# A change to a kernel

A Trainium2 kernel in raw Bass. Each change is traced through the code before it is run; then its result is given, and at the end why.

## The inputs

From the reference program:

~~~python
D_MODEL = 1024
BATCH = 1
SEQ = 256
DEPTH = 2
MEM_LEN = 256
EPS = 1e-6
N_EVEN = (DEPTH + 1) // 2
N_ODD = DEPTH // 2
MLSTM_HEADS = 4
MLSTM_DQK = 64
MLSTM_DV = 128
MLSTM_CHUNK = 64
GATE_SOFTCAP = 15.0
SB_HEADS = 4
SB_DH = 128
SB_BLOCK = 128
GDN_HEADS = 8
GDN_DK = 128
GDN_DV = 128
GDN_CONV = 4
GDN_CHUNK = 64
XA_HEADS = 4
XA_DH = D_MODEL // XA_HEADS
D_FF = 4 * D_MODEL
ML_QK = MLSTM_HEADS * MLSTM_DQK
ML_V = MLSTM_HEADS * MLSTM_DV
SB_W = SB_HEADS * SB_DH
AB_SIZES = (ML_QK, ML_QK, ML_V, ML_V, MLSTM_HEADS, MLSTM_HEADS, SB_W, SB_W, SB_W)
AB_IN = sum(AB_SIZES)
AB_OUT = ML_V + SB_W
GDN_QK = GDN_HEADS * GDN_DK
GDN_VW = GDN_HEADS * GDN_DV
GDN_CONV_CH = 2 * GDN_QK + GDN_VW
C_SIZES = (GDN_CONV_CH, GDN_VW, GDN_HEADS, GDN_HEADS)
C_IN = sum(C_SIZES)
HEAD_DIM = 64
ROPE_DIM = HEAD_DIM // 4
ROPE_THETA = 500000.0
N_FOX_HEADS = 8
N_DSA_HEADS = 8
N_MOBA_HEADS = D_MODEL // HEAD_DIM
DSA_KV_RANK = 128
DSA_NOPE_DIM = HEAD_DIM - ROPE_DIM
DSA_V_DIM = HEAD_DIM
def setup_inputs(seed=0):
    out = dict(first_inputs(seed))
    for name, value in second_inputs(seed + 1).items():
        if name != "x":
            out[name + "_2"] = value
    return out
def setup_inputs(seed=0):
    import zlib
    import numpy as np
    out = dict(_drawn_inputs(seed))
    spreads = {}
    factors = {'ab_b_i': 8.0,
     'ab_head_gain': 5.139,
     'c_head_gain': 6.787,
     'xa_norm': 8.0,
     'mem_norm': 8.0,
     'attn_norm_2': 5.035,
     'ffn_norm_2': 4.976,
     'final_norm_2': 2.839,
     'g_ckv_2': 8.0,
     'conv_b_2': 8.0}
    for name, (base, spread) in spreads.items():
        noise = np.random.default_rng([zlib.crc32(name.encode()), seed]).standard_normal(out[name].shape)
        drawn = base * np.exp(spread * noise) if base else spread * noise
        out[name] = jnp.asarray(drawn.astype(out[name].dtype))
    for name, factor in factors.items():
        out[name] = (out[name] * factor).astype(out[name].dtype)
    return out
~~~

## The kernel

This version passes the check below. Parts that the changes do not touch are left out, as marked.

~~~python
from contextlib import ExitStack
import numpy as np
import concourse.bass as bass
from concourse import mybir
F32 = mybir.dt.float32
F32R = mybir.dt.float32r
I32 = mybir.dt.int32
ACT = mybir.ActivationFunctionType
ALU = mybir.AluOpType
AX = mybir.AxisListType.X
P = 128
T = 256
TT = T // P
D = 1024
C = D // P
# ... lines 16 to 20 left out
RING = 6
LEAD = 3
BANKS = 4
ML_H, SB_H, GD_H, XA_H, FOX_H, DSA_H, IDX_H, MOBA_H = 4, 4, 8, 4, 8, 8, 4, 16
FF = 4096
FF2 = 2816
FF2_C = FF2 // P
TOPK = 64
LEVELS = 7
def stream_plan():
# ... lines 31 to 41 stand in the diff
    add("up0", D, 2 * FF2); add("down0", FF2, D)
    add("odd_in", D, 3 * D); add("odd_out", D, D)
    add("up1", D, 2 * FF2); add("down1", FF2, D)
    return plan
N_PANELS = sum(n for _, n in stream_plan())
FIRST = {}
for _name, _n in stream_plan():
    FIRST[_name] = FIRST.get("end", 0)
    FIRST["end"] = FIRST[_name] + _n
CONSTS = {}
# ... lines 52 to 73 left out
class Counts:
    def __init__(self, eng, sems):
        self.eng, self.sems, self.seen = eng, sems, {}
    def expect(self, name, n=1):
        self.seen[name] = self.seen.get(name, 0) + n
        return self.seen[name]
    def more(self, name, n=1):
        self.eng.wait_ge(self.sems(name), self.expect(name, n))
def build_program(nc, panels, consts_in, smalls_in, x_in, mem_in, pos_in, out):
    with ExitStack() as ctx:
# ... lines 84 to 86 left out
        def sem(name):
            if name not in sems:
                sems[name] = ctx.enter_context(nc.semaphore(name))
            return sems[name]
# ... lines 91 to 131 left out
        def pair(ap):
            return ap.rearrange("p (a b) -> p a b", b=T)
# ... lines 134 to 157 left out
        HALF = GD_H // 2
# ... lines 159 to 163 left out
        gd_row = lambda i: mixT[0:GD_H, (4 + i) % C, :]
# ... lines 165 to 193 left out
        xq, xk, xv = area(0, 8, T), area(2048, 8, T), area(4096, TT, D)
# ... lines 195 to 203 left out
        def _(sp):
            first = CONSTS["ident"][0]
            sp.dma_start(xT[:, :, :], x_in).then_inc(sem("stream_here"), 16)
            sp.dma_start(consts[:, 0:first], consts_in[:, 0:first]).then_inc(sem("smalls_here"), 16)
            sp.dma_start(angle_i[:, :], pos_in.partition_broadcast(P)).then_inc(sem("smalls_here"), 16)
            sp.dma_start(smalls[:, :], smalls_in).then_inc(sem("smalls_here"), 16)
            for s in range(RING):
                if s == 3:
                    sp.dma_start(consts[:, first:], consts_in[:, first:]).then_inc(sem("consts_here"), 16)
# ... lines 213 to 242 left out
        def _(pe):
# ... lines 244 to 270 left out
            def project(who, freed_by, src, k_chunks, m_tiles, need=None, skip=(), then=None, after=None):
                for m0 in range(0, m_tiles, 2):
                    o = bank(who, freed_by)
                    for m in range(m0, m0 + 2):
                        half, k = o[:, (m - m0) * T:(m - m0 + 1) * T], 0
                        while k < k_chunks:
                            n, b0 = divmod(state["block"], PANEL)
                            s, blocks = n % RING, min(PANEL - b0, k_chunks - k)
                            state["block"] += blocks
                            if m in skip:
                                pe.wait_ge(sem("lo_made"), 2 * n + 2)
                                state["used"] += 1
                                k += blocks
                                continue
                            arriving = need and m == 0
                            if b0 == 0 and not arriving:
                                pe.wait_ge(sem("hi_made"), n + 1)
                            for i in range(2):
                                for b in range(b0, b0 + blocks):
                                    kk, cols = k + b - b0, slice(b * P, (b + 1) * P)
                                    last = kk == k_chunks - 1
                                    if i == 0:
                                        if arriving:
                                            need(kk)
                                            low_ready(n, b)
                                        mm(half, ring_hi[:, s, cols], src[0][:, kk, :], kk == 0, False)
                                        mm(half, ring_hi[:, s, cols], src[1][:, kk, :], False, False)
                                    if i == 1 and not arriving:
                                        low_ready(n, b)
                                    if i == (0 if arriving else 1):
                                        state["used"] += b == PANEL - 1
                                        full = last and (m == m0 + 1 or m + 1 in skip)
                                        mm(half, ring_lo[:, s, cols], src[0][:, kk, :], False, last,
                                           who if full else None)
                            k += blocks
                    if then and m0 == 0:
                        then()
                    if after:
                        after(m0 // 2)
            def project_tokens(who, freed_by, src, n_banks):
                for p in range(n_banks):
                    o = bank(who, freed_by)
                    n = state["block"] // PANEL
                    state["block"] += 2 * PANEL
                    s = n % RING
                    hi, lo = (r[:, s:s + 2, :].rearrange("p m (k c) -> p m k c", c=P) for r in (ring_hi, ring_lo))
                    pe.wait_ge(sem("hi_made"), n + 2)
                    for t in range(TT):
                        half = o[:, t * T:(t + 1) * T]
                        ts = slice(t * P, (t + 1) * P)
                        for k in range(C):
                            mm(half, src[0][:, k, ts], hi[:, :, k, :], k == 0, False)
                            mm(half, src[1][:, k, ts], hi[:, :, k, :], False, False)
                        if t == 0:
                            pe.wait_ge(sem("lo_made"), 2 * (n + 2))
                        for k in range(C):
                            end = t == TT - 1 and k == C - 1
                            state["used"] += 2 if end else 0
                            mm(half, src[0][:, k, ts], lo[:, :, k, :], False, k == C - 1, who if end else None)
# ... lines 330 to 332 left out
            def norm_sums(added=0):
                o = bank("act", "norm_used")
                chunks = ([0, 1] if added else []) + list(range(2 * added, C))
                for k in chunks:
                    if k == 0 and added:
                        told.more("squares_added")
                    elif k % 2 == 0:
                        told.more("squared")
                    mm(o[:, 0:T], ones, sq[:, k, :], k == 0, k == chunks[-1], "act" if k == chunks[-1] else None)
            def pairs_of(name):
                def need(k):
                    if k % 2 == 0:
                        told.more(name)
                return need
            x_parts, mix_parts = (x_hi, x_lo), (mix_hi, mix_lo)
            def softmax_heads(heads, scores, values):
                at = {}
                for s in range(heads + 3):
                    if s < heads:
                        scores(s, bank("dve", "smax"))
                    if 2 <= s < heads + 2:
                        h = s - 2
                        o = bank("act", "act_out")
                        at[h] = told.seen["act_out"]
# ... lines 357 to 363 left out
                        pe.wait_ge(sem("act_out"), at[h])
# ... lines 365 to 371 left out
            def out_project():
                project("dve", "resid", mix_parts, C, 8, need=pairs_of("mix_parts"))
            def attend(name, pairs, keys, values, bias=None):
                at = {}
                feats = told.seen.get("mix_lo", 0)
                for s in range(pairs + 4):
# ... lines 378 to 388 left out
                    if 2 <= s < pairs + 2:
# ... lines 390 to 395 left out
                        at[s - 2] = told.seen["act_out"]
                    if 3 <= s < pairs + 3:
                        p = s - 3
                        pe.wait_ge(sem("act_out"), at[p])
# ... lines 400 to 405 left out
                            mm(a, pt[:, P:T], v[0], True, False)
                            mm(a, pt[:, T:T + P], v[1], False, True, "dve" if i else None)
                    if s >= 4:
                        p = s - 4
                        pe.wait_ge(sem("head_scaled"), told.seen["head_scaled"] - min(1, pairs + 3 - s))
                        head_cols[name, p] = state["act"] % BANKS
                        o = bank("act", "mix_lo")
                        for t in range(TT):
                            flip(o[:, t * P:(t + 1) * P], pair_out[p % 2][:, t * P:(t + 1) * P], "act" if t else None)
# ... lines 415 to 428 stand in the diff
                            mm(o[:, t * T:(t + 1) * T], xq[:, 2 * h + c, t * P:(t + 1) * P], xk[:, 2 * h + c, :],
                               c == 0, c == 1, "dve" if t and c else None)
                def values(h):
                    return [(c * T, lambda k, c=c: xv[:, k, h * T + c * P:h * T + (c + 1) * P])
                            for c in range(2)]
                softmax_heads(XA_H, scores, values)
                out_project()
            def mlp(l):
                hidden_from[f"w1_{l}"] = state["dve"] % BANKS
                project("dve", "hidden", x_parts, C, FF // P, need=pairs_of("stream_parts"),
                        then=lambda: norm_sums(added=4))
                at = told.seen["hidden"] - FF // P // 2
                project("dve", "resid", (h_hi, h_lo), FF // P, C,
                        need=lambda k: pe.wait_ge(sem("hidden"), at + k // 2 + 1) if k % 2 == 0 else None)
            def ffn(l):
                hidden_from[f"up{l}"] = state["dve"] % BANKS
                project("dve", "ff_hidden", x_parts, C, 2 * FF2_C, need=pairs_of("stream_parts"),
                        then=lambda: norm_sums(added=4))
                at = told.seen["ff_hidden"] - FF2_C
                project("dve", "resid", (f_hi, f_lo), FF2_C, C,
                        need=lambda k: pe.wait_ge(sem("ff_hidden"), at + k + 1))
# ... lines 450 to 453 left out
            norm_sums()
# ... lines 455 to 459 left out
            project("act", "act_out", x_parts, C, 8, need=pairs_of("normed"), then=gates_ab)
            project_tokens("act", "act_out", x_parts, 2)
# ... lines 462 to 493 left out
            def mlstm_products(s):
                if s in (2, 3):
                    project_tokens("act", "act_out", x_parts, 1)
                else:
                    project("act", "act_out", x_parts, C, 2)
            sb_at = told.seen["act_out"]
            mlstm_products(0)
            pe.wait_ge(sem("act_out"), sb_at)
            pe.wait_ge(sem("consts_here"), 16)
            for s in range(SB_H + 2):
                if s == 1:
                    norm_sums()
# ... lines 506 to 513 left out
            pe.wait_ge(sem("act_out"), told.seen["act_out"])
# ... lines 515 to 517 left out
                flip(o[:, 4 * t:4 * t + 4], ab_rows[0:ML_H, 0, t * P:(t + 1) * P], "dve" if t == 1 else None)
            ml_rows(0)
            for s in range(ML_H + 1):
                if s + 1 < ML_H:
                    ml_rows(s + 1)
                if s < ML_H:
                    ml_scores(s)
                if s:
                    ml_out(s - 1)
            def mlstm_norms(i):
# ... lines 528 to 534 stand in the diff
            mlp(0)
            norm_sums(added=3)
            def gates_c():
                o = bank("dve", "gate_sums")
                w_ba = small("w_ba").rearrange("p (k c) -> p k c", k=C)
                narrow(o[0:GD_H, 0:T], w_ba, sq, 0, 8)
                narrow(o[0:GD_H, T:2 * T], w_ba, sq, 8, 16, who="dve")
            def head_norm():
                told.more("squared")
                mm(bank("act", "norm_used"), ones, qk_sq[state["head"] % 2], True, True, "act")
                state["head"] += 1
            project("dve", "conv", x_parts, C, 24, need=pairs_of("normed"), then=gates_c,
                    after=lambda i: head_norm() if i >= 7 else None)
# ... lines 548 to 556 left out
            project("act", "gate", x_parts, C, 8, after=with_gates)
            told.more("qk", GD_H)
            for half in range(2):
                for s in range(HALF + 1):
                    if s < HALF:
                        h = half * HALF + s
                        mm(bank("dve", "gb"), sel[0:GD_H, h, :], mixT[0:GD_H, 4:6, :], True, True, "dve")
# ... lines 564 to 578 left out
                for k in range(LEVELS):
                    y_at = {}
                    for g in range(2):
                        told.more("b_ready")
                        if k == 0:
# ... lines 584 to 586 left out
                            t_at[g] = told.seen["t_ready"]
                        else:
# ... lines 589 to 592 left out
                            y_at[g] = told.seen["y_ready"]
                    for g in range(2 if k else 0):
# ... lines 595 to 605 left out
                        t_at[g] = told.seen["t_ready"]
                pe.wait_ge(sem("t_ready"), told.seen["t_ready"])
                at = {}
                for hh in range(HALF):
# ... lines 610 to 612 left out
                    at[hh] = told.seen["act_out"]
                for hh in range(HALF):
                    pe.wait_ge(sem("act_out"), at[hh])
                    o = bank("act", "act_out")
                    mm(o[:, 0:P], gd_kd[:, 2 * hh, :], gd_y[:, 2 * hh, :], True, True, "act")
                    at[hh] = told.seen["act_out"]
                for hh in range(HALF):
                    pe.wait_ge(sem("act_out"), at[hh])
                    o = bank("act", "act_out")
                    mm(o[:, 0:P], gd_tt[:, 2 * hh + 1, :], gd_vb[:, 2 * hh + 1, :], True, False)
                    mm(o[:, 0:P], gd_y[:, 2 * hh + 1, :], gd_b[:, 2 * hh, :], False, True, "act")
                    at[hh] = told.seen["act_out"]
                for hh in range(HALF):
                    h = half * HALF + hh
                    pe.wait_ge(sem("act_out"), at[hh])
                    o = bank("act", "osq")
                    mm(o[:, 0:P], gd_y[:, 2 * hh, :], gd_attn[:, 2 * hh, :], True, True)
                    mm(o[:, P:2 * P], gd_b[:, 2 * hh + 1, :], gd_attn[:, 2 * hh + 1, :], True, False)
                    mm(o[:, P:2 * P], gd_b[:, 2 * hh, :], qkv4[:, 0, h, P:2 * P], False, True, "act")
                for g in range(2):
# ... lines 633 to 639 stand in the diff
            norm_sums(added=3)
            norm_sums()
            def gates_even():
                o = bank("dve", "gate_sums")
                w_fi = small("w_fi").rearrange("p (k c) -> p k c", k=C)
                narrow(o[0:FOX_H, 0:T], w_fi, sq, 0, 8)
                for t in range(TT):
                    for k in range(C):
                        mm(o[:, T + 4 * t:T + 4 * t + 4], sq[:, k, t * P:(t + 1) * P], w_fi[:, k, 8:12], k == 0,
                           k == C - 1, "dve" if t and k == C - 1 else None)
            project("act", "act_out", x_parts, C, 4, need=pairs_of("normed"), then=gates_even)
            rope_from = told.seen["act_out"]
            project("act", "act_out", x_parts, C, 2, skip=(1,))
            ckv_at = told.seen["act_out"]
# ... lines 654 to 656 left out
            pe.wait_ge(sem("act_out"), ckv_at)
            mm(bank("act", "norm_used")[:, 0:T], ones, sq[:, 0, :], True, True, "act")
            project("act", "act_out", x_parts, C, 4)
            dq_at = told.seen["act_out"]
            pe.wait_ge(sem("roped"), told.seen["roped"])
# ... lines 662 to 677 left out
            project("act", "act_out", x_parts, C, 8)
            project_tokens("act", "act_out", x_parts, 2)
            rotate(ev[:, EV_DQ:EV_DQ + 2, :], dq_at)
            rotate(ev[:, EV_DQ + 2:EV_DQ + 4, :], dq_at)
            pe.wait_ge(sem("act_out"), told.seen["act_out"])
# ... lines 683 to 690 left out
            pe.wait_ge(sem("roped"), told.seen["roped"])
            pe.wait_ge(sem("dsa_keys"), told.seen["dsa_keys"])
# ... lines 693 to 697 left out
            project("dve", "moba_qk", x_parts, C, 16, need=pairs_of("stream_parts"),
                    then=lambda: norm_sums(added=4))
            for n in range(8):
                rotate((mo_q if n < 4 else mo_k)[:, 2 * (n % 4):2 * (n % 4) + 2, :], n + 1, "moba_qk")
                if n % 2:
                    project_tokens("act", "act_out", x_parts, 1)
            pe.wait_ge(sem("roped"), told.seen["roped"])
            pe.wait_ge(sem("act_out"), told.seen["act_out"])
# ... lines 706 to 710 left out
            norm_sums(added=3)
        @block.scalar
        def _(act):
            told = Counts(act, sem)
            state = {"n": 0, "norm": 0, "split": 0}
            said, last = {}, []
            def tell(ins, name):
                said[name] = said.get(name, 0) + 1
                ins.then_inc(sem(name), 1)
                last[:] = [name]
# ... lines 721 to 726 left out
            def reach(stage, i=0):
                while state["split"] <= min(FIRST[stage] + i + LEAD, N_PANELS - 1):
                    n = state["split"]
                    state["split"] += 1
                    act.wait_ge(panel_here[n % RING], 16 * (n // RING + 1))
                    tell(act.activation(ring_hi[:, n % RING, :], ring[:, n % RING, :], ACT.Copy), "hi_made")
            def take():
                n = state["n"]
                state["n"] += 1
                settle()
                act.wait_ge(sem("act_full"), n + 1)
                return ps_act[:, n % BANKS, :]
            def copy_out(dst, scale=1.0, name="act_out", cols=2 * T, func=ACT.Copy):
                src = take()[:, 0:cols]
                if len(dst.shape) == 3:
                    src = src.rearrange("p (a b) -> p a b", b=dst.shape[2])
                tell(act.activation(dst, src, func, scale=scale), name)
            def squares(stage, k, added=0):
                for c in range(0, C, 2):
                    reach(stage, -(-(c + 2) * k // PANEL) - 1)
                    told.more("resid")
                    tell(act.activation(sq[:, c:c + 2, :], xT[:, c:c + 2, :], ACT.Square),
                         "to_add" if c < 2 * added else "squared")
            def log_exp():
                act.preload_act_table_set("natural_log_exp_and_others")
            def rsqrt(cols, mean):
                log_exp()
                o = take()
                r = rstd[:, state["norm"] % 2, 0:cols]
                state["norm"] += 1
                step(act.activation(r, o[:, 0:cols], ACT.Ln, bias=eps, scale=mean))
                tell(act.activation(r, r, ACT.Exp, scale=-0.5), "rstd")
            def softmax_heads(heads, drain):
                for s in range(heads + 3):
# ... lines 761 to 766 left out
                    if 2 <= s < heads + 2:
                        copy_out(probs_t[(s - 2) % 2], cols=2 * T)
                    if s >= 3:
                        drain(s - 3)
            def attend(pairs, chunk):
                for s in range(pairs + 4):
# ... lines 773 to 779 left out
                        tell(ins, "pair_exp")
                    if 2 <= s < pairs + 2:
                        for i in range(2):
                            copy_out(pair_pt[(s - 2) % 2][:, i, :], cols=T + P)
                    if s >= 4:
                        tell(act.activation(mix_hi[:, chunk + s - 4, :], take()[:, 0:T], ACT.Copy), "mix_hi")
            def values_out(dst):
                tell(act.activation(dst, take().rearrange("p (t h d) -> p t h d", t=2, d=64), ACT.Copy), "act_out")
            def logs(dst, src):
                log_exp()
# ... lines 790 to 808 stand in the diff
            def hidden_bank():
                n = state["hidden"]
                state["hidden"] += 1
                return ps_dve[:, n % BANKS, :]
            def mlp(l):
                state["hidden"] = hidden_from[f"w1_{l}"]
                reach(f"w1_{l}", 1)
                rsqrt(T, 1.0 / D)
                for m in range(0, FF // P, 2):
                    reach(f"w1_{l}", m + 1)
# ... lines 819 to 822 left out
                    tell(act.activation(h_hi[:, m:m + 2, :], pair(o), ACT.Copy), "hidden_hi")
                squares(f"w2_{l}", FF // P, 3)
            def ffn(l):
                state["hidden"] = hidden_from[f"up{l}"]
                reach(f"up{l}", 1)
                rsqrt(T, 1.0 / D)
                for m in range(FF2_C):
                    reach(f"up{l}", 2 * m + 1)
# ... lines 831 to 840 left out
            reach("ab_in", -1)
            rsqrt(T, 1.0 / D)
# ... lines 843 to 848 left out
            for p, (dst, scale) in enumerate(drains):
                reach("ab_in", 2 * p + 1)
                copy_out(dst, scale=scale)
            reach("ab_in", 13)
            copy_out(ml_q)
            r = lambda i: ab_rows[0:ML_H, i, :]
            told.more("gate_sums")
            act.activation(r(3), r(3), ACT.Tanh, scale=1.0 / 15)
# ... lines 857 to 862 left out
            drains = [(ml_q, {}), (ml_k, {"scale": 64 ** -0.5})]
            drains += [(ml_v[:, :, p * T:(p + 1) * T], {}) for p in range(2)]
            drains += [(ml_gate[:, 2 * p:2 * p + 2, :], {}) for p in range(2)]
            for s in range(SB_H + 2):
                reach("ab_in", min(13 + 2 * s, 23))
                if s == 1:
                    rsqrt(T, 1.0 / D)
                if s >= 2:
                    copy_out(mixT[:, ML_H + s - 2, :], cols=T, name="mix_out")
                if s < SB_H:
                    o = pair(take())
# ... lines 874 to 879 left out
                if s <= SB_H:
                    reach("ab_in", 15 + 2 * s)
                    copy_out(drains[s + 1][0], **drains[s + 1][1])
            settle()
            tell(act.activation(ml_gate, ml_gate, ACT.Sigmoid), "ml_gate")
            log_exp()
            told.more("cols")
            for h in range(ML_H):
                told.more("ml_d")
                for j in range(2):
                    ins = act.activation(ml_w[h % 2][:, j, :], ml_d[h % 2][:, j, :], ACT.Exp,
                                         bias=ab_cols[:, 4 * j + h:4 * j + h + 1])
                tell(ins, "ml_w")
            reach("xk0", 0)
# ... lines 894 to 904 stand in the diff
            reach("c_in")
            rsqrt(T, 1.0 / D)
            r = gd_row
            reach("c_in", 2)
            told.more("gate_sums")
            act.activation(r(1), r(2), ACT.Sigmoid)
            act.activation(r(5)[:, 0:1], small("c_a_log", GD_H), ACT.Exp)
            reach("c_in", 4)
            settle()
# ... lines 914 to 920 left out
            for p in range(8):
                reach("c_in", 2 * p + 1)
# ... lines 923 to 925 left out
            for h in range(GD_H):
# ... lines 927 to 931 left out
                reach("c_in", 2 * (h + 7) + 1)
                if h >= 5:
                    p = h - 5
                    copy_out(gate[:, 2 * p:2 * p + 2, :], name="gate")
                if h >= 2:
                    told.more("qk")
                rsqrt(2 * T, 1.0)
            reach("c_in", 31)
            copy_out(gate[:, 6:8, :], name="gate")
            reach("xk1", 0)
# ... lines 942 to 945 left out
            for half in range(2):
                for s in range(HALF + 1):
                    if s < HALF:
# ... lines 949 to 955 left out
                        tell(act.activation(gd_kc[h % 2], gd_cols[:, 0, h:h + 1], ACT.Exp, scale=-1.0,
                                       bias=gd_gb[h % 2][:, 0, P - 1:P]), "decays")
                    if s:
                        hh, h = s - 1, half * HALF + s - 1
                        act.wait_ge(sem("decays"), h + 1)
                        o = take()
                        for j, (dst, scale) in enumerate((
# ... lines 963 to 965 left out
                            ins = act.activation(dst, o[:, j * P:(j + 1) * P], ACT.Copy, scale=scale)
# ... lines 967 to 971 left out
                for k in range(1, LEVELS):
                    for g in range(2):
                        copy_out(gd_y[:, 4 * g:4 * g + 4, :], name="y_ready")
                for hh in range(HALF):
                    o = take()
                    act.activation(gd_y[:, 2 * hh, :], o[:, 0:P], ACT.Copy)
                    tell(act.activation(gd_y[:, 2 * hh + 1, :], o[:, P:2 * P], ACT.Copy, scale=-1.0), "act_out")
                for j in range(2):
                    for hh in range(HALF):
                        copy_out(gd_b[:, 2 * hh + j, :], cols=P)
                for hh in range(HALF):
                    h = half * HALF + hh
                    o = take()
                    act.activation(qkv4[:, 2, h, :], o[:, 0:T], ACT.Copy)
                    tell(act.activation(sq[:, 4 + hh, :], o[:, 0:T], ACT.Square), "osq")
                if half:
# ... lines 988 to 994 stand in the diff
            reach("even_in")
            rsqrt(T, 1.0 / D)
            for c in range(0, C, 2):
                told.more("renewed", 2)
                tell(act.activation(sq[:, c:c + 2, :], xT[:, c:c + 2, :], ACT.Square), "squared")
            rsqrt(T, 1.0 / D)
            r = lambda i: ev_rows[0:FOX_H, i, :]
            reach("even_in", 2)
            told.more("gate_sums")
            tell(logs(r(2), r(1)), "gate_logs")
            reach("even_in", 1)
            copy_out(ev[:, 0:2, :])
            reach("even_in", 3)
            copy_out(ev[:, 2:4, :])
            reach("even_in", 5)
            o = take()
            act.activation(sq[:, 0, :], o[:, 0:T], ACT.Square)
            tell(act.activation(ev[:, EV_CKV, :], o[:, 0:T], ACT.Copy), "act_out")
            rsqrt(T, 1.0 / P)
            for p in range(2):
                reach("even_in", 2 * p + 7)
                copy_out(ev[:, EV_DQ + 2 * p:EV_DQ + 2 * p + 2, :], scale=0.125)
            reach("even_in", 10)
            for i in range(4):
                if i >= 2:
                    told.more("idx_used")
                copy_out(idx_r[i % 2], name="idx_relu", func=ACT.Relu)
            for k in range(2):
                copy_out(dv[:, 8 * k:8 * k + 8, 0:64])
            for p in range(2):
                reach("even_in", 2 * p + 11)
                copy_out(ev[:, EV_FQ + 2 * p:EV_FQ + 2 * p + 2, :], scale=0.125)
            for p in range(2):
                reach("even_in", 2 * p + 15)
                copy_out(ev[:, EV_FK + 2 * p:EV_FK + 2 * p + 2, :])
            for p in range(2):
                reach("even_in", 2 * p + 19)
                values_out(fv[:, :, 0:64].rearrange("p (t h) d -> p t h d", t=2)[:, :, 4 * p:4 * p + 4, :])
            tell(act.activation(sel_r, const("sel"), ACT.Copy), "sel_ready")
            reach("even_out")
# ... lines 1035 to 1038 left out
            reach("odd_in", 1)
            rsqrt(T, 1.0 / D)
            told.more("norm_columns", TT)
            for p in range(4):
                reach("odd_in", 2 * p + 17)
                o = pair(take())
                for t in range(TT):
                    ins = act.activation(mo_v[:, 16 * t + 4 * p:16 * t + 4 * p + 4, 0:64],
                                         o[:, t, :].rearrange("p (h d) -> p h d", d=64), ACT.Copy,
                                         scale=mo_norm[:, t:t + 1])
                tell(ins, "act_out")
            reach("odd_out")
# ... lines 1051 to 1053 left out
            rsqrt(T, 1.0 / D)
        @block.vector
        def _(dve):
            told = Counts(dve, sem)
            state = {"n": 0, "norm": 0}
            said, last = {}, []
            def tell(ins, name):
                said[name] = said.get(name, 0) + 1
                ins.then_inc(sem(name), 1)
                last[:] = [name]
# ... lines 1064 to 1069 left out
            def take():
                n = state["n"]
                state["n"] += 1
                settle()
                dve.wait_ge(sem("dve_full"), n + 1)
                return ps_dve[:, n % BANKS, :]
            def factors(cols, mean=1.0 / D):
                n = norm_banks[state["norm"]]
                f = rstd[:, state["norm"] % 2, 0:cols]
                m = ps_act[:, n % BANKS, 0:cols]
                state["norm"] += 1
                settle()
                told.more("rstd")
                step(dve.scalar_tensor_tensor(m, m, EPS / mean, f, ALU.add, ALU.mult))
                step(dve.scalar_tensor_tensor(m, m, -0.5 * mean, f, ALU.mult, ALU.mult))
                tell(dve.scalar_tensor_tensor(f, m, 1.5, f, ALU.add, ALU.mult), "norm_used")
                settle()
                return f
            def spread(ap, n):
                return ap.rearrange("p (a b) -> p a b", a=1).broadcast_to((ap.shape[0], n, ap.shape[1]))
            def renorm(x, gain, name, f=None):
                if f is None:
                    f = factors(T)
# ... lines 1093 to 1099 left out
            def norm(gain, x_free=None):
                f = factors(T)
                def whole(c0):
                    for c in range(c0, c0 + 2):
                        ins = dve.scalar_tensor_tensor(sq[:, c, :], xT[:, c, :], gain[:, c:c + 1], f, ALU.mult,
                                                       ALU.mult)
                    tell(ins, "dve_step")
                if x_free:
                    for c in range(0, C, 2):
                        whole(c)
                    told.more(*x_free)
                for c in range(0, C, 2):
                    if not x_free:
                        whole(c)
                    in_parts(x_hi, x_lo, sq, slice(c, c + 2), "normed")
            def residual(gain=None, add=0):
                def add_squares(c):
                    told.more("to_add")
                    if c:
                        settle()
                        tell(dve.tensor_tensor(sq[:, 0:2, :], sq[:, 0:2, :], sq[:, c:c + 2, :], ALU.add),
                             "squares_added" if c == 2 * add - 2 else "dve_step")
                for c in range(0, C, 2):
                    if c >= 4 and c - 4 < 2 * add:
                        add_squares(c - 4)
                    o = pair(take())
                    tell(dve.tensor_tensor(xT[:, c:c + 2, :], xT[:, c:c + 2, :], o, ALU.add), "resid")
                    if gain is None:
                        continue
                    settle()
                    for i in (c, c + 1):
                        ins = dve.tensor_scalar(x_hi[:, i, :], xT[:, i, :], gain[:, i:i + 1], None, ALU.mult)
                    step(ins)
                    for i in (c, c + 1):
                        ins = dve.scalar_tensor_tensor(x_lo[:, i, :], xT[:, i, :], gain[:, i:i + 1],
                                                       plain(x_hi[:, i, :]), ALU.mult, ALU.subtract)
                    tell(ins, "stream_parts")
                for c in range(C - 4, 2 * add, 2):
                    add_squares(c)
# ... lines 1139 to 1149 left out
            def attend(name, pairs, mask, chunk):
                for s in range(pairs + 5):
                    if s < pairs:
                        b, m = pair_scores[s % 3], pair_max[s % 3]
                        for i in range(2):
                            o = take()
# ... lines 1156 to 1169 left out
                    if 3 <= s < pairs + 3:
                        p = s - 3
                        o = take()[:, 0:260].rearrange("p (a b) -> p a b", b=65)
# ... lines 1173 to 1177 left out
            def softmax_heads(heads, mask):
                for s in range(heads + 1):
                    if s < heads:
                        o = take()
# ... lines 1182 to 1193 left out
                                                    rowsum[h % 3][:, 2 + t:3 + t], None, ALU.mult)
                        tell(ins, "pnorm")
            def rope(raw):
                o = pair(take())
                dve.tensor_tensor(rope_tmp, o, spread(sinT[:, :], 2), ALU.mult)
                step(dve.tensor_tensor(raw, raw, spread(cosT[:, :], 2), ALU.mult))
                tell(dve.tensor_tensor(raw, raw, rope_tmp, ALU.add), "roped")
            def causal_mask(name):
                return pair(const(name))
# ... lines 1203 to 1209 stand in the diff
            def mlp(l):
                f = spread(factors(T), 2)
                assert state["n"] % BANKS == hidden_from[f"w1_{l}"]
                for m in range(0, FF // P, 2):
                    o = pair(take())
                    tell(dve.scalar_tensor_tensor(o, o, 0.0, f, ALU.max, ALU.mult), "relu")
                    cs = slice(m, m + 2)
                    told.more("hidden_hi")
                    tell(dve.tensor_tensor(h_lo[:, cs, :], o, plain(h_hi[:, cs, :]), ALU.subtract), "hidden")
                residual(add=3)
            def ffn(l, gain, add):
                f = spread(factors(T), 2)
# ... lines 1222 to 1224 left out
                for m in range(FF2_C):
                    y = ff_y[m % 4]
                    o = pair(take())
# ... lines 1228 to 1238 left out
                residual(gain, add)
# ... lines 1240 to 1261 left out
            norm(small("mix_norm")[:, 0:C])
            r = lambda i: ab_rows[0:ML_H, i, :]
            told.more("tables")
            o = take()
# ... lines 1266 to 1276 left out
            for s in range(SB_H + 1):
                if s == 2:
                    memory_f = factors(T)
# ... lines 1280 to 1284 left out
                if s:
                    z = sb_z[(s - 1) % 2]
                    o = pair(take())
# ... lines 1288 to 1290 left out
            tell(dve.tensor_copy(ab_cols[:, 0:8], take()[:, 0:8]), "cols")
            causal_t = causal_mask("causal_t")
            def ml_rows(h):
                o = take()
                dve.scalar_tensor_tensor(ml_d[h % 2], spread(o[:, 0:T], 2), -1.0, causal_t, ALU.mult, ALU.add)
                tell(dve.tensor_copy(ml_e[h % 3], o[:, T:2 * T]), "ml_d")
            ml_rows(0)
            for s in range(ML_H + 1):
                if s + 1 < ML_H:
                    ml_rows(s + 1)
                if s < ML_H:
                    o = pair(take())
# ... lines 1303 to 1305 left out
                if s:
                    h = s - 1
                    o = take()
# ... lines 1309 to 1312 left out
            told.more("mix_out", 4)
            mix_half(2)
            told.more("ml_gate")
            for g in range(2):
                f = factors(2 * T, 1.0 / P)
                for i in range(2):
                    h = 2 * g + i
                    ins = dve.scalar_tensor_tensor(hm[:, h, :], hm[:, h, :], small("ab_head_gain")[:, h:h + 1],
                                                   f[:, i * T:(i + 1) * T], ALU.mult, ALU.mult)
                step(ins)
# ... lines 1323 to 1329 stand in the diff
            w = small("c_conv_w").rearrange("p (m j) -> p m j", j=4)
            def conv(p):
                if p >= 4:
                    told.more("silu")
                o, y = pair(first if p == 0 else take()), conv_y[p % 4]
                for j in range(3, -1, -1):
                    n = 3 - j
                    for i in range(2):
                        m = 2 * p + i
                        if n == 0:
# ... lines 1340 to 1346 left out
            first, o = take(), take()
            conv(0)
            r = gd_row
            dve.tensor_copy(r(2), o[0:GD_H, 0:T])
            tell(dve.tensor_scalar(r(3), o[0:GD_H, T:2 * T], small("c_dt_bias", GD_H), None, ALU.add), "gate_sums")
# ... lines 1352 to 1356 left out
            for c in range(2):
                ins = dve.tensor_tensor_scan(r(0)[:, c * P:(c + 1) * P], one[0:GD_H, 0:P], r(4)[:, c * P:(c + 1) * P],
                                             0.0, ALU.mult, ALU.add)
            tell(ins, "gate_rows")
            def head_scale(h):
                f = factors(2 * T, 1.0)
# ... lines 1363 to 1369 left out
            for h in range(4, GD_H):
                head_scale(h)
            step(dve.tensor_copy(gd_cols[:, 0:4, :], take()[:, 0:32].rearrange("p (a b) -> p a b", b=8)))
# ... lines 1373 to 1377 left out
            def mix_heads(half):
                for g in range(2):
                    f = factors(2 * T, 1.0 / P)
                    h = half * HALF + 2 * g
                    v = qkv4[:, 2, h:h + 2, :]
                    step(dve.scalar_tensor_tensor(v, v, small("c_head_gain"), pair(f), ALU.mult, ALU.mult))
                    tell(dve.tensor_tensor(mixT[:, h:h + 2, :], v, gate[:, h:h + 2, :], ALU.mult), "mixed")
            for half in range(2):
                for s in range(HALF + 1):
# ... lines 1387 to 1389 left out
                    if s < HALF:
                        h = half * HALF + s
                        o = take()
                        dve.tensor_copy(gd_gb[h % 2], pair(o))
                        tell(dve.tensor_tensor(gd_dec[h % 2], o[:, 0:T].rearrange("p (c s) -> p c s", c=2),
                                          spread(chunk_mask, 2), ALU.add), "gb")
                    if s:
                        h, hh = half * HALF + s - 1, s - 1
                        o = take().rearrange("p (c a b) -> p c a b", c=2, a=2)
# ... lines 1399 to 1406 left out
                def cut(k, g):
                    settle()
                    tell(dve.tensor_tensor(gd_b[:, 4 * g:4 * g + 4, :], gd_at[:, 4 * g:4 * g + 4, :],
                                      spread(levels[:, k, :], 4), ALU.mult), "b_ready")
                def renew(m, g):
                    o = take().rearrange("p (j b) -> p j b", b=P)
# ... lines 1413 to 1416 left out
                for g in range(2):
                    dve.wait_ge(sem("b_ready"), half * 2 * LEVELS + g + 1)
                    o = take().rearrange("p (j b) -> p j b", b=P)
                    gs = slice(4 * g, 4 * g + 4)
                    dve.tensor_tensor(gd_tt[:, gs, :], spread(ident, 4), gd_b[:, gs, :], ALU.subtract)
                    tell(dve.tensor_tensor(gd_t[:, gs, :], spread(ident, 4), o, ALU.subtract), "t_ready")
                    cut(1, g)
                for k in range(1, LEVELS):
                    for g in range(2):
                        if k < LEVELS - 1:
                            renew(gd_t, g)
                            cut(k + 1, g)
                        renew(gd_tt, g)
# ... lines 1430 to 1436 stand in the diff
            norm(small("attn_norm_2")[:, 0:C])
            r = lambda i: ev_rows[0:FOX_H, i, :]
            o = take()
            dve.tensor_copy(iw, o[:, T:T + 8].rearrange("p (a b) -> p a b", b=4))
            tell(dve.tensor_scalar(r(1), o[0:FOX_H, 0:T], small("b_fox_f_2", FOX_H), None, ALU.add), "gate_sums")
            told.more("gate_logs")
            step(log_sigmoid(r(1), r(2)))
            step(dve.tensor_tensor_scan(r(3), one, r(2), 0.0, ALU.mult, ALU.add))
            step(dve.tensor_scalar(r(0), r(3), -1.0, None, ALU.mult))
# ... lines 1446 to 1452 left out
            f = factors(T, 1.0 / P)
            tell(dve.scalar_tensor_tensor(ckv_n, ev[:, EV_CKV, :], small("g_ckv_2"), f, ALU.mult, ALU.mult), "ckv")
            causal = causal_mask("causal")
            for i in range(4):
                told.more("idx_relu")
                t, first = divmod(i, 2)
                for ii in range(2):
                    ih = first + 2 * ii
# ... lines 1461 to 1478 left out
            for g in range(2):
                tell(dve.tensor_tensor(dk[:, 2 * g:2 * g + 2, :], pair(take()), spread(ev[:, EV_KR, :], 2), ALU.add),
# ... lines 1481 to 1485 left out
            residual(ffn_gain[:, 0:C], add=4)
            ffn(0, small("attn_norm_2")[:, C:2 * C], 4)
            f = factors(T)
# ... lines 1489 to 1493 left out
            for n in range(8):
                raw = (mo_q if n < 4 else mo_k)[:, 2 * (n % 4):2 * (n % 4) + 2, :]
                tell(dve.scalar_tensor_tensor(raw, pair(take()), 0.125 if n < 4 else 1.0, spread(f, 2), ALU.mult,
# ... lines 1497 to 1501 left out
            residual(ffn_gain[:, C:2 * C], add=4)
# ... lines 1503 to 1512 left out
def weight_stream(i):
# ... lines 1514 to 1518 left out
    pad = np.zeros((D, 48), e.dtype)
    up = []
    for l in range(2):
        w = i["w_up_2"][l].reshape(D, 2, FF2_C, P).transpose(0, 2, 1, 3)
        up.append(w.reshape(D, 2 * FF2))
    out = {"ab_in": [sq_, sk, sv, mq, mk, mv, mo], "ab_out": [i["ab_w_out"][0]],
           "c_in": [i["c_w_in"][0][:, 0:4096]], "c_out": [i["c_w_out"][0]],
           "even_in": [iq, ik, ik, kr, pad, kr, pad, ckv, np.zeros((D, P), e.dtype), dq, fq, fk, fv],
           "even_out": [i["w_out_even_2"][0]], "odd_in": [i["w_in_odd_2"][0]], "odd_out": [i["w_out_odd_2"][0]],
           "up0": [up[0]], "up1": [up[1]], "down0": [i["w_down_2"][0]], "down1": [i["w_down_2"][1]]}
    for l in range(2):
        for n, name in (("xk", "xa_wk"), ("xv", "xa_wv"), ("xq", "xa_wq"), ("xo", "xa_wo")):
# ... lines 1531 to 1563 left out
def constants():
# ... lines 1565 to 1579 left out
    first = i[:, None, None] + P * np.arange(2)[None, :, None]
    other = t[None, None, :]
    put("causal", np.where(other <= first, 0.0, -BIG))
    put("causal_t", np.where(first <= other, 0.0, -BIG))
    put("strict_t", np.where(first < other, 0.0, -BIG))
    put("strict01_t", np.where(first < other, 1.0, 0.0))
# ... lines 1586 to 1601 left out
def kernel(**inputs):
# ... lines 1603 to 1617 left out
    return np.ascontiguousarray(y.transpose(1, 0, 2).reshape(D, T).T).reshape(1, T, D)
~~~

## The check

Each version is built for the chip and then run in the instruction-level simulator with its race detector on. The run must end, and the outputs must be finite and agree with the reference within bounds. A version can fail by a data race, a semaphore race, a deadlock, NaN or inf, wrong values, a read of memory that it has not written, or a refusal by the build. The simulator fills memory that was never written with NaN and refuses most reads of bytes that still belong to an earlier tile. The race detector takes semaphore waits and drains, with what follows from them, as order. Queue order serves between TensorE's matmuls and transposes, except in the row-tile case below; on another engine it does not order a compute instruction's write after an earlier compute instruction's read, whatever the distance. It also counts as data races, when nothing orders them, two engines on one PSUM bank and 32-partition quadrant, reads included; two matmuls from different row tiles of one tiling mode into one bank and quadrant; and two Pool instructions in which different Q7 cores both read or both write the same 16 partitions, the cores being counted from each operand's start partition. A wait on an engine's compute instruction covers its earlier compute instructions. Most reads of SBUF or PSUM bytes last written under another tensor's name are refused, padding included.

## Change 1, to the kernel above

~~~diff
--- before.py
+++ after.py
@@ -31,11 +31,11 @@
     plan = []
     def add(name, k, m):
         plan.append((name, k * m // (P * P * PANEL)))
-    add("ab_in", D, 3 * D); add("xk0", D, D); add("ab_out", D, D)
+    add("ab_in", D, 3 * D); add("xk0", D, D); add("xv0", D, D); add("ab_out", D, D)
     for l in range(2):
         if l:
-            add("c_in", D, 4 * D); add("xk1", D, D); add("c_out", D, D)
-        for n in ("xv", "xq", "xo"):
+            add("c_in", D, 4 * D); add("xk1", D, D); add("xv1", D, D); add("c_out", D, D)
+        for n in ("xq", "xo"):
             add(f"{n}{l}", D, D)
         add(f"w1_{l}", D, FF); add(f"w2_{l}", FF, D)
     add("even_in", D, 22 * P); add("even_out", D, D)
@@ -415,14 +415,13 @@
                 return feats
             def out_project_chunks(feats):
                 project("dve", "resid", mix_parts, C, 8, need=lambda k: pe.wait_ge(sem("mix_lo"), feats + k + 1))
-            def memory_keys(after=None):
+            def memory_side(after=None):
                 project("act", "mem_keys", x_parts, C, 8, need=pairs_of("mem_parts"), after=after)
+                project_tokens("act", "mem_values", x_parts, 4)
             def xa():
-                project_tokens("act", "mem_values", x_parts, 2)
-                norm_sums(added=4)
-                project_tokens("act", "mem_values", x_parts, 2)
-                project("act", "act_out", x_parts, C, 8, need=pairs_of("normed"))
-                pe.wait_ge(sem("act_out"), told.seen["act_out"])
+                project("dve", "xa_q", x_parts, C, 8, need=pairs_of("stream_parts"),
+                        then=lambda: norm_sums(added=4))
+                pe.wait_ge(sem("xa_q"), told.seen["xa_q"])
                 def scores(h, o):
                     for t in range(TT):
                         for c in range(2):
@@ -528,7 +527,7 @@
                 for g in range(2 if i == 1 else 0):
                     told.more("squared")
                     mm(bank("act", "norm_used"), ones, sq[:, 2 * g:2 * g + 2, :], True, True, "act")
-            memory_keys(mlstm_norms)
+            memory_side(mlstm_norms)
             project("dve", "resid", mix_parts, C, 8,
                     need=lambda k: told.more("mix_parts", 3 if k == 0 else 1) if k in (0, 2) else None)
             xa()
@@ -633,7 +632,7 @@
                     pe.wait_ge(sem("osq"), told.seen["osq"] - 2 + 2 * g)
                     mm(bank("act", "norm_used"), ones, sq[:, 4 + 2 * g:6 + 2 * g, :], True, True, "act")
                 if half:
-                    memory_keys()
+                    memory_side()
             out_project()
             xa()
             mlp(1)
@@ -790,19 +789,19 @@
                 step(act.activation(dst, src, ACT.Abs))
                 step(act.activation(dst, dst, ACT.Exp, scale=-1.0))
                 return act.activation(dst, dst, ACT.Ln, bias=1.0)
-            def memory_keys(l, start, stop):
+            def memory_side(l, start, stop):
                 for p in range(start, stop):
                     reach(f"xk{l}", 2 * p + 1)
                     copy_out(xk[:, 2 * p:2 * p + 2, :], name="mem_keys")
+                if stop == 4:
+                    if l:
+                        told.more("mixed", GD_H // 2)
+                    for p in range(4):
+                        reach(f"xv{l}", 2 * p + 1)
+                        copy_out(xv[:, :, p * T:(p + 1) * T], name="mem_values")
             def xa(l):
-                for p in range(4):
-                    reach(f"xv{l}", 2 * p + 1)
-                    if p == 2:
-                        rsqrt(T, 1.0 / D)
-                    copy_out(xv[:, :, p * T:(p + 1) * T], name="mem_values")
-                for p in range(4):
-                    reach(f"xq{l}", 2 * p + 1)
-                    copy_out(xq[:, 2 * p:2 * p + 2, :], scale=(D // XA_H) ** -0.5)
+                reach(f"xq{l}", 1)
+                rsqrt(T, 1.0 / D)
                 reach(f"xo{l}")
                 softmax_heads(XA_H, lambda h: copy_out(mixT[:, 2 * h:2 * h + 2, :], name="mix_out"))
                 squares(f"xo{l}", C, 4)
@@ -894,11 +893,11 @@
             for g in range(2):
                 told.more("ml_h", 2)
                 tell(act.activation(sq[:, 2 * g:2 * g + 2, :], hm[:, 2 * g:2 * g + 2, :], ACT.Square), "squared")
-            memory_keys(0, 0, 2)
+            memory_side(0, 0, 2)
             rsqrt(2 * T, 1.0 / P)
             told.more("memory_normed", C)
             rsqrt(2 * T, 1.0 / P)
-            memory_keys(0, 2, 4)
+            memory_side(0, 2, 4)
             squares("ab_out", C, 4)
             xa(0)
             mlp(0)
@@ -988,7 +987,7 @@
                     told.more("mixed", 2)
                 for g in range(2):
                     rsqrt(2 * T, 1.0 / P)
-            memory_keys(1, 0, 4)
+            memory_side(1, 0, 4)
             squares("c_out", C, 4)
             xa(1)
             mlp(1)
@@ -1203,7 +1202,12 @@
             xa_gain, mlp_gain, ffn_gain = small("xa_norm"), small("mlp_norm"), small("ffn_norm_2")
             zero = const("zero")
             def xa(l):
-                norm(xa_gain[:, l * C:(l + 1) * C], ("mem_values", 4))
+                first = take()
+                f = spread(factors(T), 2)
+                for p in range(4):
+                    o = pair(take() if p else first)
+                    tell(dve.scalar_tensor_tensor(xq[:, 2 * p:2 * p + 2, :], o, (D // XA_H) ** -0.5, f, ALU.mult,
+                                                  ALU.mult), "xa_q")
                 softmax_heads(XA_H, pair(zero.broadcast_to((P, TT * T))))
                 mix_parts([1, 1, 1, 1])
                 residual(mlp_gain[:, l * C:(l + 1) * C], add=4)
@@ -1323,7 +1327,7 @@
                 step(dve.tensor_tensor(mixT[:, 2 * g:2 * g + 2, :], hm[:, 2 * g:2 * g + 2, :],
                                        ml_gate[:, 2 * g:2 * g + 2, :], ALU.mult))
             mix_half(0)
-            residual(add=4)
+            residual(xa_gain[:, 0:C], add=4)
             xa(0)
             mlp(0)
             norm(small("mix_norm")[:, C:2 * C])
@@ -1430,7 +1434,7 @@
             mem_parts()
             mix_heads(1)
             mix_parts([0, 0, 0, 0])
-            residual(add=4)
+            residual(xa_gain[:, C:2 * C], add=4)
             xa(1)
             mlp(1)
             renorm(xT, small("final_norm"), "renewed")
~~~

### Trace

1. The hunks in order, without judgement.
- Plan: "xv0" and "xv1" move ahead of "ab_out" and "c_out" in `stream_plan`. FIRST, the ring slots and the panel order change.
- PE `memory_keys` becomes `memory_side`, with four "mem_values" banks from `project_tokens` appended. `xa` projects xq into ps_dve banks, semaphore "xa_q", with `norm_sums(added=4)` after the first bank.
- PE: the two call sites are renamed.
- ACT `memory_side(l, start, stop)`: when stop is 4 it also drains xv, preceded for l=1 by `told.more("mixed", GD_H // 2)`. ACT `xa` loses the xv and xq drains and keeps one `rsqrt`.
- ACT: the calls become (0,0,2), (0,2,4) and (1,0,4).
- DVE `xa`: `norm` and its wait for "mem_values" 4 go; five takes' worth of work shrinks to four banks of `scalar_tensor_tensor` into xq with "xa_q".
- DVE: both `residual(add=4)` calls now pass the xa gain and so write x_hi and x_lo.

2. Stream order. An entry of 1024x1024 gives one fixed number of panels, and `add` runs once for each of xv0 and xv1 before and after, so N_PANELS stays. For l=0 the PE consumes ab_in, xk0, xv0, ab_out, xq0, xo0. That is memory_side (8 m-tiles of xk, then four token banks of xv), the resid projection, xa_q, and out_project. ACT reaches xk0, xv0, then `squares("ab_out", C, 4)`, `reach("xq0", 1)`, `reach("xo0")`. The orders agree. The host's `weight_stream` packing is partly left out, so its layout choice for xv cannot be read.

3. Bank counts on the act side. memory_side on the PE fills 4 banks for keys and 4 for values. In layer 0 the callback `mlstm_norms` puts its norm banks between the first key banks. ACT takes keys p=0,1, rsqrt, rsqrt, keys p=2,3, then values p=0..3. `after(m0 // 2)` with i=1 runs after the second key bank, which matches. The PE then adds the norm bank of `norm_sums(added=4)` inside xa, and ACT takes it in `rsqrt(T, 1.0 / D)`. The counts agree.

4. Bank counts on the dve side. The xa_q projection fills bank 0, then norm_sums runs on an act bank, then banks 1 to 3. DVE does `first = take()`, `factors(T)`, then three more takes. Could the PE block before norm_sums, while DVE waits in `factors`? The first bank is finished before `then()`; its four pairs need "stream_parts", which `residual` tells once per pair, four in all. The squares come from `squares(..., 4)`, where c = 0, 2, 4, 6 are all below 8 and go to "to_add". Then `residual(add=4)` performs the adds for c=2,4,6 and names the last "squares_added". No circle there.

5. Is x_hi overwritten while the token matmuls still read it? `residual(gain)` first does `take()`, which waits "dve_full" for a resid bank that the PE fills after all xk and xv matmuls. The Trainium skill's TensorE page says matmuls start and complete in program order, so this write follows the reads. Closed by `dve.wait_ge(sem("dve_full"), n + 1)`.

6. Who orders PE reads of xv after ACT's copies, now that DVE no longer waits for "mem_values"? The PE waits `pe.wait_ge(sem("xa_q"), told.seen["xa_q"])`. DVE tells "xa_q" only after `factors`, which waits "rstd". ACT tells that rstd in xa(l), after the four xv copies. A wait on an engine's compute instruction covers its earlier compute instructions, so the chain holds for xv and for xk.

7. xq is now written by DVE instead of ACT. The operands are PSUM `o`, an immediate, and SBUF `f`, with SBUF output: one PSUM tensor input, legal. The multiplication by f after the projection matches the x parts holding x times gain without the norm factor. The factor `(D // XA_H) ** -0.5` is kept.

8. What area(4096, TT, D) shares in layer 0 stands in lines left out, so whether xv meets ml buffers there cannot be settled.

9. ACT, layer 1, the added wait. `told` is the `Counts` of ACT, and `more(name, n)` calls `expect`, which does `self.seen[name] = self.seen.get(name, 0) + n`; the wait is for the running sum, not for n. Which "mixed" waits come earlier on ACT? In the half loop, the hunk context shows `told.more("mixed", 2)` directly under `if half:`. For half=0 it is skipped; for half=1 it runs and seen becomes 2. It waits for >= 2.

10. Next, `memory_side(1, 0, 4)`: p = 0..3 drain xk1, stop == 4, l = 1, so `told.more("mixed", GD_H // 2)` with GD_H = 8 adds 4. seen becomes 2 + 4 = 6, and ACT executes wait_ge(mixed, 6).

11. Who increments "mixed"? `mix_heads(half)` runs `for g in range(2)` and each trip ends in one `tell(dve.tensor_tensor(mixT[:, h:h + 2, :], ...), "mixed")`, and `tell` does `then_inc(sem(name), 1)`. One call gives 2. `mix_heads(1)` stands in the last DVE hunk. The half-0 call must be in a left-out place, because ACT's earlier wait for 2 comes before the rsqrt that half 1's factors need. The total is 2 + 2 = 4. A pair of heads per increment gives GD_H // 2 = 4 as the absolute total, which is the number the new line adds on top of 2 already counted.

12. Could another instruction supply the missing 2? The layer-0 mix on DVE ends in `step(dve.tensor_tensor(mixT...))`, not in "mixed"; other printed names are "mix_parts", "mix_out", "mix_hi", "mix_lo". No printed line after `mix_heads(1)` tells "mixed". If one earlier had, the existing wait for 2 would not cover half 0's mixing. The semaphore therefore stops at 4.

13. Consequence. ACT stands at >= 6 before draining the first xv1 bank. The PE fills the four value banks, then out_project needs "mix_parts" and produces the resid banks. DVE passes `mix_heads(1)`, mix_parts and the first resid takes. `residual(..., add=4)` then waits `told.more("to_add")`, which ACT tells only in `squares("c_out", C, 4)` after the blocked wait. DVE stops; the PE stops on "stream_parts" or the squares. All three wait for ever.

14. Weighing. The unmet wait in step 10 is fixed by arithmetic and holds on every schedule. A layer-0 overlap of xv would come earlier in time but rests on unseen addresses. The other new handoffs (steps 5 and 6) close. The forecast is a hang at ACT's "mixed" wait in layer 1.

Verdict before the run: it deadlocks (chance of passing: 6 in 100).

### Result

The version deadlocked.

~~~text
DeadlockException: Deadlock detected!
simulate(): machine quiescent with 47 timeline(s) still parked — deadlock:
  core 0 I-15480: parked on SemWait { wait: SyncWait { sync_type: semaphore, id: 181, ant_name: Some("mixed"), wait_mode: sem_ge_imm, wait_value: Some(6), wait_reg: None }, receive_overhead_ns: 4 }
  core 0 I-163: parked on SemWait { wait: SyncWait { sync_type: semaphore, id: 113, ant_name: Some("hi_made"), wait_mode: sem_ge_reg, wait_value: None, wait_reg: Some("Pool_tmp_160") }, receive_overhead_ns: 35 }
  core 0 I-18017: parked on SemWait { wait: SyncWait { sync_type: semaphore, id: 118, ant_name: Some("dve_full"), wait_mode: sem_ge_imm, wait_value: Some(133), wait_reg: None }, receive_overhead_ns: 7 }
  core 0 I-19616: parked on SemWait { wait: SyncWait { sync_type: semaphore, id: 110, ant_name: Some("panels_used"), wait_mode: sem_ge_reg, wait_value: None, wait_reg: Some("SP_tmp_71") }, receive_overhead_ns: 0 }
[cut]
~~~

## Trying a fix

Steps 9 to 12 found it: instruction I-15480 is parked on "mixed" for 6, the 2 already counted plus `GD_H // 2`, while `mix_heads` supplies 4. The repair must ask for the remaining 2, so that ACT still waits for half 1 before it writes xv.

~~~diff
--- before.py
+++ after.py
@@ -796,5 +796,5 @@
                 if stop == 4:
                     if l:
-                        told.more("mixed", GD_H // 2)
+                        told.more("mixed", 2)
                     for p in range(4):
                         reach(f"xv{l}", 2 * p + 1)
~~~

The running count becomes 4, which `mix_heads(1)` reaches: its two `factors` calls need only the rstd updates that ACT tells before `memory_side(1, 0, 4)`. So ACT goes on to the xv1 banks, the squares and "to_add". The remaining risk is a race that the hang hid, in the code behind the blocked wait, against buffers in the unseen area layout. The bank counts agree, so a pass is more likely than not. Chance of passing: 77 in 100.

The patched version passed the check.

The run confirms that both halves' increments meet the wait for 4, and that no race had been hidden behind the hang; the patched version was not run on a chip. The patch cures the fault, keeps the whole change and gives up no overlap the change made. Passing an absolute 4 to `act.wait_ge` at the same place would serve too. That the layer 0 copies need no such wait is shown by the pass.

## Why change 1 failed

The deciding rule comes from the code: `Counts.more` adds its argument to `self.seen` and waits for the sum, so an absolute total may be passed only where nothing has been counted yet.

Before the change these lines needed no such wait. ACT drained xv1 in `xa(1)`, after `squares("c_out", C, 4)` had waited on "resid", which DVE tells after both `mix_heads` calls. Moving the drain ahead of `squares` took that order away.

A chip would hang too: the Trainium skill's page on debugging hangs lists unsatisfiable semaphore waits as a cause (not run on a chip).

The trace in hindsight. The forecast was right, by the real cause. Steps 9 to 11 decided it.
Step 13 is false in "The PE fills the four value banks". ACT's last reach before the wait, `reach("xk1", 7)` with LEAD 3, makes panels up to the third of xv1. Each value bank needs two panels, so one bank fills and the PE stops on hi_made at the second. It therefore neither reaches `out_project` nor stops on "stream_parts" or the squares. Also false there is that DVE passes "the first resid takes" and stops on "to_add": no resid bank fills, which fits the wait parked on dve_full 133, likely the first resid `take()`.
Step 1 is false in "five takes' worth of work": the removed `norm` makes no `take()`.
Steps 2 and 8 left the host packing and the area overlap to left-out lines; the patched version's pass settles both for the check. Step 11 placed the half-0 `mix_heads` call in left-out lines by inference; the patched wait for 4 being met supports it.

To carry over. When a wait is added through a helper that keeps a running count, add up what that engine has already counted on the semaphore and compare the sum with every increment. Pass the number still outstanding, not the total.
